# A change to a kernel

A Trainium2 kernel in raw Bass. Each change is traced through the code before it is run; then its result is given, and at the end why.

## The inputs

From the reference program:

~~~python
D_MODEL = 2048
BATCH = 1
SEQ = 512
DEPTH = 1
CHUNK = 64
HEAD_DIM = 64
SWA_Q_HEADS = D_MODEL // 128
SWA_KV_HEADS = SWA_Q_HEADS // 4
SWA_WINDOW = 128
SWA_WINDOW_CHUNKS = SWA_WINDOW // CHUNK
SB_HEADS = D_MODEL // 128
SB_BLOCK = 128
N_MEM = 256
X_HEADS = 4
X_HEAD_DIM = 128
FFN_HIDDEN = -(-8 * D_MODEL // 768) * 256
ROPE_THETA = 10000.0
NORM_EPS = 1e-6
NEG_INF = -1e30
SWA_Q_W = SWA_Q_HEADS * HEAD_DIM
SWA_KV_W = SWA_KV_HEADS * HEAD_DIM
SB_W = SB_HEADS * HEAD_DIM
IN_SPLITS = (SWA_Q_W, SWA_Q_W + SWA_KV_W, SWA_Q_W + 2 * SWA_KV_W,
             SWA_Q_W + 2 * SWA_KV_W + SB_W, SWA_Q_W + 2 * SWA_KV_W + 2 * SB_W)
IN_WIDTH = SWA_Q_W + 2 * SWA_KV_W + 3 * SB_W
kernel_name = "hybrid_swa_sink_stickbreaking_gated_block"
_drawn_inputs = setup_inputs
def setup_inputs(seed: int = 0) -> dict:
    key = jax.random.key(seed)
    ks = jax.random.split(key, 24)
    f32 = jnp.float32
    def w(k, shape, fan_in):
        return jax.random.normal(k, shape, f32) * (fan_in ** -0.5)
    def gain(k, shape):
        return 1.0 + 0.02 * jax.random.normal(k, shape, f32)
    x = jax.random.normal(ks[0], (BATCH, SEQ, D_MODEL), f32)
    mem = jax.random.normal(ks[1], (BATCH, N_MEM, D_MODEL), f32)
    offset = jax.random.randint(ks[2], (BATCH, 1), 0, 4096, dtype=jnp.int32)
    positions = (jnp.arange(SEQ, dtype=jnp.int32)[None, :] + offset).astype(jnp.int32)
    return {
        "x": x,
        "mem": mem,
        "positions": positions,
        "norm_mix_g": gain(ks[3], (DEPTH, D_MODEL)),
        "w_in": w(ks[4], (DEPTH, D_MODEL, IN_WIDTH), D_MODEL),
        "sinks": 0.5 * jax.random.normal(ks[5], (DEPTH, SWA_Q_HEADS), f32),
        "w_branch_a": w(ks[6], (DEPTH, SWA_Q_W, D_MODEL), SWA_Q_W),
        "w_branch_b": w(ks[7], (DEPTH, SB_W, D_MODEL), SB_W),
        "w_gate": w(ks[8], (DEPTH, D_MODEL, 2 * D_MODEL), D_MODEL),
        "b_gate": 0.02 * jax.random.normal(ks[9], (DEPTH, 2 * D_MODEL), f32),
        "w_out": w(ks[10], (DEPTH, D_MODEL, D_MODEL), D_MODEL),
        "norm_cross_g": gain(ks[11], (DEPTH, D_MODEL)),
        "norm_mem_g": gain(ks[12], (DEPTH, D_MODEL)),
        "w_xq": w(ks[13], (DEPTH, D_MODEL, X_HEADS * X_HEAD_DIM), D_MODEL),
        "w_xkv": w(ks[14], (DEPTH, D_MODEL, 2 * X_HEADS * X_HEAD_DIM), D_MODEL),
        "w_xo": w(ks[15], (DEPTH, X_HEADS * X_HEAD_DIM, D_MODEL), X_HEADS * X_HEAD_DIM),
        "norm_ffn_g": gain(ks[16], (DEPTH, D_MODEL)),
        "w_gu": w(ks[17], (DEPTH, D_MODEL, 2 * FFN_HIDDEN), D_MODEL),
        "w_down": w(ks[18], (DEPTH, FFN_HIDDEN, D_MODEL), FFN_HIDDEN),
        "final_norm_g": gain(ks[19], (D_MODEL,)),
    }
def setup_inputs(seed=0):
    import zlib
    import numpy as np
    out = dict(_drawn_inputs(seed))
    spreads = {}
    factors = {'norm_mix_g': 6.066,
     'sinks': 8.0,
     'b_gate': 8.0,
     'norm_cross_g': 8.0,
     'norm_mem_g': 8.0,
     'norm_ffn_g': 4.146,
     'final_norm_g': 2.915}
    for name, (base, spread) in spreads.items():
        noise = np.random.default_rng([zlib.crc32(name.encode()), seed]).standard_normal(out[name].shape)
        drawn = base * np.exp(spread * noise) if base else spread * noise
        out[name] = __import__('jax').numpy.asarray(drawn.astype(out[name].dtype))
    for name, factor in factors.items():
        out[name] = (out[name] * factor).astype(out[name].dtype)
    return out
~~~

## The kernel

This version passes the check below. Parts that the changes do not touch are left out, as marked.

~~~python
import numpy as np
from contextlib import ExitStack, contextmanager
import concourse.bass as bass
from concourse import mybir
P = 128
D = 2048
S = 512
KT = D // P
HD = 64
HALF = HD // 2
SWA_HEADS, SWA_KV = D // 128, D // 128 // 4
SWA_W, KV_W = SWA_HEADS * HD, SWA_KV * HD
# ... lines 13 to 17 left out
FFN = -(-8 * D // 768) * 256
UK = 8
RING = 4
AHEAD = RING - 1
GROUP = 4
GROUPS = FFN // P // GROUP
# ... lines 24 to 37 left out
DIRECT = 2
MIXES = (FFN // P - DIRECT) // 2
MIX_UNITS = 8
U_MIX = U_FFN + 4 * DIRECT
U_DOWN = U_MIX + MIX_UNITS * MIXES
# ... lines 43 to 54 left out
SH = S // 2
PIECES = [(m, slice(0, S)) for m in range(WHOLE)] + [(m, slice(SH * h, SH * (h + 1))) for h in range(2)
# ... lines 57 to 59 left out
SCALED = [(0, 0, 4), (0, 4, 8), (0, 8, 12), (0, 12, 16), (1, 0, 4), (1, 4, 8), (1, 8, 12), (1, 12, 14), (1, 14, 16)]
# ... lines 61 to 69 left out
ROPED_FOR = tuple(max(ROPED.index(f"q{2 * d + 1}"), ROPED.index(f"k{2 * d // 4}")) + 1 for d in range(DUOS))
ROTATED = ((3, 4), (5, 6), (8, 9))
SB_OFF = (0, 512, 1024, 896)
SB_LEN = tuple(S - P * j for j in range(QT))
SB_COLS = sum(SB_LEN)
ROUND = float(3 << 22)
TWO_PI = (6.28125, 0.0019350051879882812, float(2 * np.pi - 6.28125 - 0.0019350051879882812))
PI_DOWN = 3.1415925
MERGED_EARLY = 6
WARMING = 12
B11, B12, B21, B22 = ((slice(UK * k, UK * (k + 1)), slice(S // 2 * t, S // 2 * (t + 1)))
                      for k in range(2) for t in range(2))
# ... lines 82 to 92 stand in the diff
    def at(self, k=0):
        v = self.n + k
        for i, stride in self.loops:
            v = i * stride + v
        return v
    def add(self, k=1):
        self.n += k
@contextmanager
def repeat(eng, times, strides):
    with eng.Fori(0, times) as i:
        began = [(t, t.n, s) for t, s in strides]
# ... lines 104 to 110 left out
def block_kernel(nc, w, xT, xN, memT, params, rope_const, pos, out):
    F32, F32R, BF16, I32 = mybir.dt.float32, mybir.dt.float32r, mybir.dt.bfloat16, mybir.dt.int32
    ALU, ACT, AX = mybir.AluOpType, mybir.ActivationFunctionType, mybir.AxisListType
    ctx = ExitStack()
    with ctx:
        def sb(name, shape, dt, stack=ctx):
            return stack.enter_context(nc.sbuf_tensor(name, shape, dt))
        def sem(name):
            return ctx.enter_context(nc.semaphore(name))
# ... lines 120 to 132 left out
        over_lo, over_hi = (over[:, n, :, :] for n in range(2))
# ... lines 134 to 158 left out
        with ExitStack() as a:
            sb("place_of_t_hi", [P, KT, S], F32, a)
            cg = sb("cg", [P, 2, S], F32, a)
            cu = sb("cu", [P, 2, S], F32, a)
# ... lines 163 to 176 left out
        with ExitStack() as a:
            mem = sb("mem", [P, KT, NM], F32, a)
        with ExitStack() as a:
            kx = sb("kx", [P, XH, NM], F32, a)
            vx = sb("vx", [P, 2, XH * XD], F32, a)
            s_x = sb("s_x", [P, 4, NM], F32, a)
            pt_x = sb("pt_x", [P, 2, S], F32, a)
        gt, sg = cg[:, 0, :], cu[:, 0, :]
        va_t = tuple(pr[0][:, 4 * n:4 * n + 4, :].rearrange("p a b -> p (a b)") for n in range(2))
        pos_t = qa[:, 0:S]
        gate_b, gate_a = (scaled, vt), (pos_t, rb)
# ... lines 188 to 194 stand in the diff
        half_done = sem("half_done")
        acc_free = sem("acc_free")
        par_in, pos_in, mem_in = sem("par_in"), sem("pos_in"), sem("mem_in")
        x_in = [sem(f"x_in{n}") for n in range(KT // X_TILES)]
        const_ready = sem("const_ready")
        x_tokens_in = [sem(f"x_tokens_in{t}") for t in range(QT)]
        token_squared, diag_ready, rstd_in = sem("token_squared"), sem("diag_ready"), sem("rstd_in")
        h_hi, h_lo = sem("h_hi"), sem("h_lo")
        mg_hi, mg_lo = sem("mg_hi"), sem("mg_lo")
        mem_hi, mem_lo = sem("mem_hi"), sem("mem_lo")
        cross_squared, cross_summed = sem("cross_squared"), sem("cross_summed")
# ... lines 206 to 211 left out
        u_ready, a_ready, a_hi_done, a_lo_done = (sem(n) for n in ("u_ready", "a_ready", "a_hi_done", "a_lo_done"))
        o_hi_done = sem("o_hi_done")
        ps_free = sem("ps_free")
        qk_hi_done, qk_lo_done = sem("qk_hi_done"), sem("qk_lo_done")
        tr_done, v_hi_done, va_ready = sem("tr_done"), sem("v_hi_done"), sem("va_ready")
        sig_ready, mix_ready = sem("sig_ready"), sem("mix_ready")
        ang_ready, trig_ready = sem("ang_ready"), sem("trig_ready")
        rot_ready, qa_ready = sem("rot_ready"), sem("qa_ready")
        s_done, max_ready, exp_ready, prob_ready = (sem(n) for n in ("s_done", "max_ready", "exp_ready", "prob_ready"))
        ptr_done, pt_ready = sem("ptr_done"), sem("pt_ready")
        hid_hi, hid_lo = sem("hid_hi"), sem("hid_lo")
        gate_stored, up_stored = sem("gate_stored"), sem("up_stored")
        mix_in = [sem(f"mix_in{n}") for n in range(4)]
        gate_scaled, up_scaled, sig_made, hid_mixed = (sem(n) for n in ("gate_scaled", "up_scaled", "sig_made", "hid_mixed"))
        direct_out = sem("direct_out")
        hid_in = [sem(f"hid_in{n}") for n in range(2)]
        x_spilled = [sem(f"x_spilled{n}") for n in range(2)]
        x_back = [sem(f"x_back{n}") for n in range(KT // X_TILES)]
        x_gained, t_made, t_hi_done, t_lo_done = (sem(n) for n in ("x_gained", "t_made", "t_hi_done", "t_lo_done"))
        sums_made = sem("sums_made")
        gated, hid_made, products_read = sem("gated"), sem("hid_made"), sem("products_read")
        products_done = sem("products_done")
        gate_t = nc.dram_tensor("gate_t", (FFN // P // 2, P, 2, S), F32).ap()
        up_t = nc.dram_tensor("up_t", (FFN // P // 2, P, 2, S), F32).ap()
        x_spill = nc.dram_tensor("x_spill", (P, KT, S), F32).ap()
        piece_done, gained = sem("piece_done"), sem("gained")
        out_ready, stored = sem("out_ready"), sem("stored")
        act_step, dve_step = sem("act_step"), sem("dve_step")
# ... lines 240 to 259 left out
        def hid_tile(slot, k):
            return act_tile(UK + GROUP * slot + k)
        def mix_raw(n):
            if n % 4 >= 2:
                return (over_lo, over_hi)[n % 4 - 2][:, 0:UK, SH:S]
            return raw[:, 2 * (n % 4):2 * (n % 4) + 2, :].rearrange("p r (b c) -> p (r b) c", b=4)
        def mix_half(hi, n):
            if n % 3 == 0:
                return (wm_hi if hi else wm_lo)[:]
            ring = (w_hi if hi else w_lo)[:].rearrange("p r (b c) -> p (r b) c", b=4)
            return ring[:, 7 * (n % 3 - 1):7 * (n % 3), :]
        def hid_part(slot, b):
            return slice(UK + GROUP * slot + b, UK + GROUP * slot + b + 2)
        def sig_tmp(b):
            return (cg, cu)[b // 2][:]
# ... lines 275 to 284 stand in the diff
        block = ctx.enter_context(nc.Block())
        @block.sync
        def _(sp):
            def weights(n):
                if n >= RING:
                    sp.wait_ge(lo_done, n - RING + 1)
                sp.dma_start(raw[:, n % RING, :], w[n, :, :]).then_inc(raw_in[n % RING], 16)
            def features(c):
                part = slice(X_TILES * c, X_TILES * (c + 1))
                sp.dma_start(x[:, part, :], xT[:, part, :]).then_inc(x_in[c], 16)
            def tokens(t):
                sp.dma_start(x_tokens[:, t, :], xN[:, t, :]).then_inc(x_tokens_in[t], 16)
# ... lines 297 to 314 left out
            def ring(first, end):
                with sp.Fori(first, end) as i:
                    for s in range(RING):
                        sp.wait_ge(lo_done, i * RING + (s - RING + 1))
                        sp.dma_start(raw[:, s, :], w[i * RING + s, :, :]).then_inc(raw_in[s], 16)
            ring(2, U_OUT // RING + 1)
            sp.wait_ge(unit_done, U_OUT)
            for n in range(U_OUT + RING, U_OUT + 2 * RING):
                for c in range(2 * (n % RING), 2 * (n % RING) + 2):
                    part = slice(X_TILES * c, X_TILES * (c + 1))
                    sp.dma_start(x[:, part, :], xT[:, part, :]).then_inc(x_in[c], 16)
                sp.wait_ge(lo_done, n - RING + 1)
                sp.dma_start(raw[:, n % RING, :], w[n, :, :]).then_inc(raw_in[n % RING], 16)
            sp.wait_ge(mix_ready, KT)
            sp.dma_start(mem[:], memT).then_inc(mem_in, 16)
            ring(U_OUT // RING + 2, U_XO // RING)
            def spill(c):
                part = slice(X_TILES * c, X_TILES * (c + 1))
                sp.wait_ge(acc_free, A_XO + X_TILES * (c + 1))
                sp.dma_start(x_spill[:, part, :], x[:, part, :]).then_inc(x_spilled[c // 2 % 2], 16)
# ... lines 335 to 337 left out
                    spill(n - U_XO - 7)
                if n == U_XO + 13:
                    spill(7)
                    break
            for n in range(U_XO + 14, U_MIX):
                weights(n)
            for n in range(MIX_UNITS * MIXES):
                if n == 2:
                    sp.wait_ge(unit_done, U_MIX - 1)
                elif n != 3:
# ... lines 348 to 360 stand in the diff
                sp.dma_start(x[:, part, :], x_spill[:, part, :]).then_inc(x_back[c], 16)
            def late_weights(n):
                sp.wait_ge(lo_done, U_DOWN - 3 if n < 2 else U_DOWN - 2 if n < 4 else U_DOWN + n - RING + 1)
                sp.dma_start(raw[:, n % RING, :], w[U_DOWN + n, :, :]).then_inc(raw_in[n % RING], 16)
            for n in range(4):
# ... lines 366 to 373 stand in the diff
            for c in range(4, 8):
                x_in_again(c)
            for n in range(5, UNITS - U_DOWN):
                late_weights(n)
                g, at = divmod(n - 5, KT // 2)
                if at == 0 and g and g + 1 < GROUPS:
                    sp.wait_ge(unit_done, U_DOWN + KT // 2 * g)
                    hidden_in(g + 1)
            for n, (h, first, end) in enumerate(SCALED):
                tiles_, cols = slice(first, end), slice(SH * h, SH * (h + 1))
                sp.wait_ge(out_ready, n + 1)
                sp.dma_start(out[tiles_, :, cols].rearrange("m p s -> p m s"), x[:, tiles_, cols]).then_inc(stored, 16)
            sp.wait_ge(stored, 16 * len(SCALED))
        @block.gpsimd
        def _(pool):
            step = Tally()
            def link(ins):
                ins.then_inc(sq_ready, 1)
                step.add()
                pool.wait_ge(sq_ready, step.at())
# ... lines 394 to 404 left out
            def squares(tile, tmp, total):
                link(nc.gpsimd.tensor_tensor(tmp, tile, tile, ALU.mult))
# ... lines 407 to 423 left out
                    .then_inc(cross_summed, 1)
                pool.wait_ge(cross_summed, m + 1)
            for n in range(MIX_UNITS * MIXES):
                part = mix_raw(n)
                pool.wait_ge(mix_in[n % 4], 16 * (n // 4 + 1))
                link(nc.gpsimd.tensor_tensor(part[:, 4, :], part[:, 0, :], part[:, 1, :], ALU.subtract))
                link(nc.gpsimd.tensor_tensor(part[:, 5:7, :], part[:, 0:5:4, :],
                                             part[:, 3:4, :].broadcast_to([P, 2, 2 * P]), ALU.add))
                nc.gpsimd.tensor_tensor(part[:, 7, :], part[:, 2, :], part[:, 6, :], ALU.subtract).then_inc(sums_made, 1)
            for g in range(1, GROUPS):
# ... lines 434 to 440 stand in the diff
        @block.scalar
        def _(act):
            act.dma_start(par[:], params).then_inc(par_in, 16)
            hd, step, pair, out_no, tr = Tally(), Tally(), Tally(), Tally(), Tally()
            def link(ins):
                ins.then_inc(act_step, 1)
                step.add()
                act.wait_ge(act_step, step.at())
            converted = Tally()
            def convert(ahead=RING - 1):
                s = converted.n % RING
                loop = [(i, st // RING) for i, st in converted.loops]
                turn = converted.n // RING + 1 - (MIX_UNITS * MIXES // RING if converted.n >= U_DOWN else 0)
                for i, st in loop:
                    turn = i * st + turn
                act.wait_ge(raw_in[s], turn * 16)
                if converted.loops or converted.n >= RING:
                    act.wait_ge(unit_done, converted.at(-ahead))
                nc.scalar.activation(w_hi[:, s, :], raw[:, s, :], ACT.Copy).then_inc(hi_done, 1)
                converted.add()
            def units(n=1):
                for _ in range(n):
                    convert()
# ... lines 464 to 468 left out
            convert()
# ... lines 470 to 556 left out
            def gates(gate_tiles, first, merge=lambda first, n: None):
                def turn(m):
                    units(2)
                    out_no.add(2)
                    for b in range(2):
                        units(2)
                        sigmoid(gate_tiles[b], m + (b + 2 + first))
# ... lines 564 to 598 left out
            swa = Tally()
# ... lines 600 to 656 left out
            def merged_high(first, n):
                act.wait_ge(unit_done, U_OUT - 2)
                for m in range(first, first + n):
# ... lines 660 to 669 left out
            for half, dst in ((0, act_hi), (1, act2_hi)):
                with repeat(act, 2, [(converted, 4), (out_no, 4)]) as i:
                    for b in range(4):
                        units()
                        x_high(dst[:, i * 4 + b, :], i * 4 + (b + UK * half), G_CROSS)
            act.wait_ge(unit_done, U_X)
            act.wait_ge(mem_in, 16)
            def mem_high(first, n):
                for m in range(first, first + n):
# ... lines 679 to 744 left out
            def store_gate(p):
                act.dma_start(gate_t[p, :, :, :], cg[:]).then_inc(gate_stored, 16)
            def store_up(p):
                act.dma_start(up_t[p, :, :, :], cu[:]).then_inc(up_stored, 16)
            def direct_copy(dst):
                act.wait_ge(unit_done, U_FFN + 2 * (out_no.n - A_FFN + 1))
                out_no.add()
                nc.scalar.activation(dst, acc[(out_no.n - 1) % 2][:], ACT.Copy).then_inc(acc_free, 1)
            def hidden_high(slot, b):
                part = hid_part(slot, b)
                act.wait_ge(hid_mixed, mixed_no.at(1))
                mixed_no.add()
# ... lines 757 to 767 stand in the diff
            x_gain([*range(4), *range(UK, UK + 4)])
            act.wait_ge(x_spilled[1], 64)
            x_gain([*range(4, UK), *range(UK + 4, KT)])
            act.wait_ge(cross_summed, KT)
            direct_copy(cg[:, 0, :])
            units()
            std(4, ps[0], rstd, S)
            nc.scalar.preload_act_table_set("sigmoid_and_others")
            mixed_high(0)
            units()
            mixed_high(1)
            units()
            direct_copy(cu[:, 0, :])
            units()
            mix_convert()
            direct_copy(cg[:, 1, :])
            mix_convert()
            direct_copy(cu[:, 1, :])
            act.wait_ge(acc_free, A_DOWN)
            store_gate(0)
# ... lines 788 to 797 stand in the diff
                    act.wait_ge(products_read, READ_STEPS * (2 * p - 1))
# ... lines 799 to 807 stand in the diff
                    convert(2)
# ... lines 809 to 815 stand in the diff
                    store_up(p)
                if not last:
                    mix_convert(2)
            def group(slot):
                units(2)
                sigmoid_high(slot, 0)
                units(2)
                sigmoid_high(slot, 2)
                units()
                hidden_high(slot, 0)
# ... lines 826 to 838 left out
            def final_std(h):
                cols = slice(SH * h, SH * (h + 1))
# ... lines 841 to 843 left out
            with repeat(act, (GROUPS - 1) // 2, [(converted, KT), (mixed_no, 4), (sig_no, 4)]):
# ... lines 845 to 857 left out
        def _(dve):
            hd, step, pair, out_no, tr, sig = Tally(), Tally(), Tally(), Tally(), Tally(), Tally()
            converted, swa, hid = Tally(), Tally(), Tally()
            def link(ins):
                ins.then_inc(dve_step, 1)
                step.add()
                dve.wait_ge(dve_step, step.at())
            def units(n=1):
                for _ in range(n):
                    s = converted.n % RING
                    dve.wait_ge(hi_done, converted.at(1))
                    nc.vector.tensor_tensor(w_lo[:, s, :], raw[:, s, :], f(w_hi[:, s, :]), ALU.subtract)\
                        .then_inc(lo_done, 1)
                    converted.add()
# ... lines 872 to 875 left out
            unit = Tally()
# ... lines 877 to 880 left out
            def scale_out(dst, k=2):
                unit.add(k)
                dve.wait_ge(unit_done, unit.at())
                nc.vector.tensor_tensor(dst, output()[:], rstd[:], ALU.mult).then_inc(acc_free, 1)
# ... lines 885 to 889 left out
            h = Tally()
            def x_low(dst, hi, m, gain):
                dve.wait_ge(h_hi, h.at(1))
                nc.vector.scalar_tensor_tensor(dst, x[:, m, :], par[:, bass.ds(m + gain, 1)], f(hi),
                                               ALU.mult, ALU.subtract).then_inc(h_lo, 1)
# ... lines 895 to 905 left out
            for t in range(QT):
                last = nc.vector.tensor_scalar(diag[:, P * t:P * (t + 1)], ident[:], token_stat[:, 2, t:t + 1], None,
                                               ALU.mult)
            last.then_inc(diag_ready, 1)
            units(2)
            def z_out(n):
                dve.wait_ge(z_done, hd.at(1 + n))
                nc.vector.scalar_tensor_tensor(zb[n][:], ps[n][:, 0:SB_COLS], HD ** -0.5, sb_mask[:],
                                               ALU.mult, ALU.add).then_inc(zb_ready, 1)
# ... lines 915 to 918 left out
            def running_sum(n):
                dve.wait_ge(p_ready, hd.at(1 + n))
                for at, length in zip(SB_OFF, SB_LEN):
                    cols = slice(at, at + length)
                    last = nc.vector.tensor_tensor_scan(pf[n][:, cols], ones[:, 0:1].broadcast_to([P, length]),
                                                        pf[n][:, cols], 0.0, ALU.mult, ALU.add)
# ... lines 925 to 936 left out
            qk = Tally()
# ... lines 938 to 990 left out
            nc.vector.tensor_tensor(scaled[:], ps[1][:, 0:S], rstd[:], ALU.mult).then_inc(acc_free, 1)
# ... lines 992 to 1004 left out
            mixed = Tally()
            def gates(gate_tiles, first_pass):
                def branches(m, last=False):
                    for b in range(2):
# ... lines 1009 to 1017 left out
                        nc.vector.tensor_tensor(dst if first_pass else g, output()[:], g, ALU.mult)\
# ... lines 1019 to 1041 left out
            def merged_low(first, n):
                for m in range(first, first + n):
# ... lines 1044 to 1049 left out
            link(nc.vector.tensor_scalar(sin_t[:], sin_t[:], rc[:, 0:1], None, ALU.mult))
            link(nc.vector.tensor_scalar(pos_t, sin_t[:], 1 / (2 * np.pi), None, ALU.mult))
            link(nc.vector.tensor_scalar(pos_t, pos_t, ROUND, None, ALU.add))
            link(nc.vector.tensor_scalar(pos_t, pos_t, -ROUND, None, ALU.add))
            for c in TWO_PI:
                link(nc.vector.scalar_tensor_tensor(sin_t[:], pos_t, -c, sin_t[:], ALU.mult, ALU.add))
            link(nc.vector.tensor_scalar(cos_t[:], sin_t[:], np.pi / 2, None, ALU.add))
            link(nc.vector.tensor_scalar(pos_t, cos_t[:], np.pi, -2 * np.pi, ALU.is_gt, ALU.mult))
# ... lines 1058 to 1060 left out
            def rope(r):
# ... lines 1062 to 1072 left out
                link(nc.vector.tensor_tensor(dst, chunks(output()), chunks(cos_t), ALU.mult))
                nc.vector.tensor_tensor(rb[:], rb[:], sin_t[:], ALU.mult).then_inc(acc_free, 1)
# ... lines 1075 to 1080 left out
            def swa_max(d, hf):
# ... lines 1082 to 1087 left out
                for n in range(2):
                    sink = SINK + 2 * d + n
                    last = nc.vector.tensor_scalar(st[:, 0, 4 * n:4 * n + 4], st[:, 0, 4 * n:4 * n + 4],
                                                   HD ** -0.5, par[:, sink:sink + 1], ALU.mult, ALU.max)
                link(last)
                link(nc.vector.tensor_scalar(st[:, 1, :], st[:, 0, :], -1.0, None, ALU.mult))
# ... lines 1094 to 1098 left out
            def swa_prob(d, hf):
# ... lines 1100 to 1103 left out
                nc.vector.tensor_tensor(pr[hf][:], ps[hf][:, 0:2 * S].rearrange("p (b k) -> p b k", b=8),
                                        st[:, 5, :].unsqueeze(2).broadcast_to([P, 8, P]), ALU.mult)\
# ... lines 1106 to 1120 left out
            link(nc.vector.scalar_tensor_tensor(sin_t[:], sin_t[:], rc[:, 1:2], rstd[:], ALU.mult, ALU.mult))
            link(nc.vector.tensor_tensor(cos_t[:], cos_t[:], rstd[:], ALU.mult))
# ... lines 1123 to 1173 left out
            for half, hi, lo in ((0, act_hi, act_lo), (1, act2_hi, act2_lo)):
                with repeat(dve, 2, [(converted, 4), (unit, 4), (out_no, 4), (h, 4)]) as i:
                    for b in range(4):
# ... lines 1177 to 1179 left out
                        add_out(i * 4 + (b + UK * half))
                        x_low(lo[:, i * 4 + b, :], hi[:, i * 4 + b, :], i * 4 + (b + UK * half), G_CROSS)
            def mem_low(first, n):
                for m in range(first, first + n):
                    dve.wait_ge(mem_hi, m + 1)
                    nc.vector.scalar_tensor_tensor(mem_lo_v[:, m, :], mem[:, m, :], par[:, G_MEM + m:G_MEM + m + 1],
                                                   f(mem_hi_v[:, m, :]), ALU.mult, ALU.subtract).then_inc(mem_lo, 1)
# ... lines 1187 to 1193 left out
            def kv_out(dst):
                unit.add(2)
                dve.wait_ge(unit_done, unit.at())
                nc.vector.tensor_tensor(dst, output()[:, 0:NM], mem_stat[:], ALU.mult).then_inc(acc_free, 1)
# ... lines 1198 to 1205 left out
            def x_max(n):
# ... lines 1207 to 1209 left out
                nc.vector.tensor_scalar(stat_x[:, 1, :], stat_x[:, 0, :], -XD ** -0.5, None, ALU.mult)\
                    .then_inc(max_ready, 1)
            def x_prob(n):
                dve.wait_ge(exp_ready, swa.at(1))
                link(nc.vector.reciprocal(stat_x[:, 0, :], stat_x[:, 2, :]))
                nc.vector.tensor_tensor(s_x[:], s_x[:], stat_x[:, 0, :].unsqueeze(2).broadcast_to([P, 4, NM]),
                                        ALU.mult).then_inc(prob_ready, 1)
# ... lines 1217 to 1259 left out
            half = Tally(KT // 2)
            def mixed_sums(c):
                b11, b12, b21, b22 = (x[:, UK * k + 4 * c:UK * k + 4 * c + 4, SH * t:SH * (t + 1)]
# ... lines 1263 to 1273 left out
            def mix_low(n=1):
                for _ in range(n):
                    i = converted.n - U_MIX
                    dve.wait_ge(hi_done, converted.n + 1)
                    nc.vector.tensor_tensor(mix_half(False, i), mix_raw(i)[:, 1:8, :], f(mix_half(True, i)),
                                            ALU.subtract).then_inc(lo_done, 1)
                    converted.add()
            def hidden_low(slot, b):
                part = hid_part(slot, b)
                dve.wait_ge(hid_hi, hid.at(1))
                nc.vector.tensor_tensor(act_lo[:, part, :], over_lo[:, part, :], f(act_hi[:, part, :]), ALU.subtract)\
                    .then_inc(hid_lo, 1)
                hid.add()
            def read_products(g, dst, between=lambda: None):
                n = g % 2
                out = blocks(dst[:])
                def freed(ins):
# ... lines 1291 to 1293 left out
                def half(i, h):
                    return bank(n, i)[:, SH * h:SH * (h + 1)]
                def added(to, base, product, told=link):
                    link(nc.vector.tensor_tensor(to, product(1), base, ALU.add))
                    told(nc.vector.tensor_tensor(to, product(0), to, ALU.add))
                both_tiles = [P, 2, SH]
                dve.wait_ge(products_done, len(TOLD) * g + 1)
                link(nc.vector.tensor_copy(out[:, 1, :], half(0, 1)))
                link(nc.vector.tensor_tensor(out[:, 1, :], half(0, 0), out[:, 1, :], ALU.add))
                dve.wait_ge(products_done, len(TOLD) * g + 2)
                added(out[:, 0:4:3, :], out[:, 1:2, :].broadcast_to(both_tiles), lambda h: two_banks(0, h), freed)
                dve.wait_ge(products_done, len(TOLD) * g + 3)
# ... lines 1306 to 1315 stand in the diff
                if 1 <= i < ALL_DONE - 1 and i != FIRST_DONE - 1:
                    dve.wait_ge(squared, i + 1)
                    if i > 1:
                        dve.wait_ge(squares_added, i - 1 - (i >= FIRST_DONE))
                    cols = PIECES[i][1]
                    nc.vector.tensor_tensor(sq_sum[:, cols], sq_sum[:, cols], square_tmp[i % 2][:, cols], ALU.add)\
                        .then_inc(squares_added, 1)
            def add_piece(i):
                m, cols = PIECES[i]
                dve.wait_ge(piece_done, i - WHOLE + 1)
# ... lines 1326 to 1328 left out
                nc.vector.tensor_tensor(x[:, m, cols], x[:, m, cols], src[:, 0:SH], ALU.add).then_inc(acc_free, 1)
                add_final_square(i - 1)
            def final_rstd(h):
                cols = slice(SH * h, SH * (h + 1))
# ... lines 1333 to 1335 left out
            def final_scale(n):
                h, first, end = SCALED[n]
                tiles_, cols = slice(first, end), slice(SH * h, SH * (h + 1))
                last = max(i for i, (m, part) in enumerate(PIECES) if first <= m < end
                           and part in (slice(0, S), cols))
                dve.wait_ge(gained, last + 1)
                nc.vector.tensor_tensor(x[:, tiles_, cols], x[:, tiles_, cols],
                                        rstd[:, cols].unsqueeze(1).broadcast_to([P, end - first, SH]), ALU.mult)\
                    .then_inc(out_ready, 1)
            def down(m, last=False, first=False, between=lambda: None):
                if not (first and m == 0):
                    units()
                if first:
                    dve.wait_ge(x_back[m // X_TILES], 16)
                dve.wait_ge(half_done, half.at(1))
                add_out(m)
                if last:
                    add_final_square(m - 1)
                between()
                dve.wait_ge(unit_done, unit.at(1))
                add_out(m + 1)
                if last:
                    add_final_square(m)
                unit.add()
                half.add()
                if first and m == 0:
                    units()
            units()
            mixed_sums(0)
            units()
            mixed_sums(1)
            units()
            mixed_low(0)
            units()
            mixed_low(1)
            units()
            unit.add(4 * DIRECT)
            out_no.add(2 * DIRECT)
            mix_low()
# ... lines 1375 to 1406 stand in the diff
                def times_rstd(over_, b, told):
                    tiles_ = over_[:, hid_part(slot, b), :]
                    nc.vector.tensor_tensor(tiles_, tiles_, both, ALU.mult).then_inc(told, 1)
                def next_group(n):
                    if n == 1:
                        dve.wait_ge(hid_in[slot], arrived[slot].at(64))
                        arrived[slot].add(64)
                    if n in (1, 3):
                        times_rstd(over_lo, n - 1, gate_scaled)
                    elif n in (2, 4):
                        times_rstd(over_hi, n - 2, up_scaled)
# ... lines 1418 to 1424 stand in the diff
            middle(1, True)
            middle(0)
            with repeat(dve, (GROUPS - 3) // 2, per_group):
                middle(1)
                middle(0)
            for n in range(WHOLE // 2):
                down(2 * n, last=True)
            for i in range(WHOLE, FIRST_DONE + 1):
                if i == WHOLE + 2:
                    units()
                add_piece(i)
# ... lines 1436 to 1446 left out
        def _(pe):
            u, out_no, hd, tr, swa = Tally(), Tally(), Tally(), Tally(), Tally()
            half, hid = Tally(), Tally()
# ... lines 1450 to 1467 left out
            def two_outputs(ready=None, value=None, tile=act2_tile, banks=None):
                s = u.n % RING
                pe.wait_ge(lo_done, u.at(1))
                order = [(n, k) for n in range(2) for k in range(GROUP)]
                if ready:
                    pe.wait_ge(ready, value)
                    order.remove((0, GROUP - 1))
                    order.insert(GROUP + 1, (0, GROUP - 1))
                dst = {}
                for n, k in order:
# ... lines 1478 to 1481 left out
                    if ready and (n, k) == (0, GROUP - 1):
                        pe.wait_ge(ready, value + 1)
                    ah, al = tile(k)
                    wh, wl = (t[:, s, P * (GROUP * n + k):P * (GROUP * n + k + 1)] for t in (w_hi, w_lo))
                    nc.tensor.matmul(dst[n], wh, ah, start=k == 0, stop=False)
                    nc.tensor.matmul(dst[n], wh, al, start=False, stop=False)
                    last = nc.tensor.matmul(dst[n], wl, ah, start=False, stop=k == GROUP - 1)
                    if k == GROUP - 1:
# ... lines 1490 to 1531 left out
            v_out_no = Tally(4)
# ... lines 1533 to 1538 left out
            def sb_last():
# ... lines 1540 to 1544 left out
                unit(dst, first, True, False)
# ... lines 1546 to 1551 left out
            def sb_body():
# ... lines 1553 to 1557 left out
                unit(dst, first, True, False)
# ... lines 1559 to 1563 left out
                unit(dst, first, True, False)
# ... lines 1565 to 1568 left out
            first, second = ([act_tile(UK * n + k) for k in range(UK)] for n in range(2))
# ... lines 1570 to 1657 left out
            fill = Tally()
            def filler():
                if fill.n % 2 == 0:
                    fill_dst.append(output()[:])
                unit(fill_dst[-1], second if fill.n % 2 else first, fill.n % 2 == 0, fill.n % 2 == 1)
# ... lines 1663 to 1676 left out
            assert fill.n == sum(FILLERS)
# ... lines 1678 to 1685 left out
            for b in range(4):
                unit(output()[:], first, True, True, (lambda k: (mg_lo, k + 1)) if b == 0 else None)
# ... lines 1688 to 1759 left out
            def mix_unit(g, c):
# ... lines 1761 to 1763 left out
                for at, (w_block, kind, (ks, toks)) in enumerate(PRODUCTS):
                    dst = bank(g % 2, at)
                    if c == 0 and g and at in FREED_BY:
                        pe.wait_ge(products_read, READ_STEPS * (g - 1) + FREED_BY[at])
# ... lines 1768 to 1771 left out
                    for j in range(2):
                        last = nc.tensor.matmul(dst[:, SH:S], lo[:, w_block, P * j:P * (j + 1)],
                                                src[:, 1, ks.start + 2 * c + j, toks], start=False,
                                                stop=c == 3 and j == 1)
                    if c == 3 and at in TOLD:
                        last.then_inc(products_done, 1)
                last.then_inc(unit_done, 1)
                u.add()
            def mix_groups():
                for g in range(2 * MIXES):
# ... lines 1782 to 1785 left out
            def down(slot, value, last=False, banks=None):
                pe.wait_ge(hid_lo, value)
                two_outputs(tile=lambda k: hid_tile(slot, k), banks=banks)
                for _ in range((WHOLE if last else KT) // 2 - 1):
                    two_outputs(tile=lambda k: hid_tile(slot, k))
            def final_stat(h):
                cols = slice(SH * h, SH * (h + 1))
# ... lines 1793 to 1798 left out
            def pieces():
                for i in range(WHOLE, ALL_DONE):
# ... lines 1801 to 1813 left out
                    for k in range(GROUP):
                        ah, al = (t[:, cols] for t in hid_tile((GROUPS - 1) % 2, k))
                        wh, wl = (t[:, s, P * (GROUP * b + k):P * (GROUP * b + k + 1)] for t in (w_hi, w_lo))
                        nc.tensor.matmul(dst[:, 0:SH], wh, ah, start=k == 0, stop=False)
                        nc.tensor.matmul(dst[:, 0:SH], wh, al, start=False, stop=False)
                        last = nc.tensor.matmul(dst[:, 0:SH], wl, ah, start=False, stop=k == GROUP - 1)
# ... lines 1820 to 1829 left out
            split = Tally(2)
            down(0, split.at(), banks=(READ_STEPS * (2 * MIXES - 2) + 1, READ_STEPS * (2 * MIXES - 1) + 1))
            split.add(2)
            with repeat(pe, (GROUPS - 3) // 2, [(u, KT), (out_no, 2 * KT), (split, 4)]):
                for slot in (1, 0):
                    down(slot, split.at())
                    split.add(2)
            down(1, split.at())
            split.add(2)
            down(0, split.at(), last=True)
# ... lines 1840 to 1850 left out
def quarters(first, second):
    lower, upper = ([m[D // 2 * k:D // 2 * (k + 1)].reshape(UK // 2, 2, P, P) for m in (first, second)]
# ... lines 1853 to 1860 left out
def gates_and_branches(w_gate, w_branch):
    gates, branches = ([stream(columns(w, m)) for m in range(KT)] for w in (w_gate, w_branch))
    parts = gates[:2]
    for m in range(0, KT, 2):
        parts += branches[m:m + 2] + gates[m + 2:m + 4]
    return parts
def weight_stream(w_in, w_gate, w_a, w_b, w_out, w_xq, w_xkv, w_xo, w_gu, w_down):
# ... lines 1868 to 1870 left out
    parts = [stream(columns(m, 0))[n:n + 1] for n in range(2) for m in (qb, kb, vb)]
    parts += [stream(columns(m, p)) for p in range(1, PAIRS) for m in (qb, kb, vb)]
    parts += gates_and_branches(w_gate[:, D:], w_b)
    parts += [stream(columns(va, 0)), stream(columns(va, 1))]
    parts += [stream(columns({"k": ka, "q": qa}[name[0]], int(name[1]))) for name in ROPED]
    parts += gates_and_branches(w_gate[:, :D], w_a)
    parts += [stream(w_out, True), stream(w_xq[:, :XD]), stream(w_xkv), stream(w_xq[:, XD:]), stream(w_xo)]
    for t in range(DIRECT):
        parts += [stream(columns(w_gu, t)), stream(columns(w_gu, FFN // P + t))]
    for t in range(DIRECT, FFN // P, 2):
        parts += [quarters(columns(w_gu, at + t), columns(w_gu, at + t + 1)) for at in (0, FFN // P)]
    width = GROUP * P
    rows = w_down.reshape(FFN // P // 2, 2 * P, D)[ORDER].reshape(FFN, D)
    parts += [stream(rows[width * g:width * (g + 1)]) for g in range(GROUPS)]
    return np.concatenate(parts)
# ... lines 1886 to 1917 left out
~~~

## The check

Each version is built for the chip and then run in the instruction-level simulator with its race detector on. The run must end, and the outputs must be finite and agree with the reference within bounds. A version can fail by a data race, a semaphore race, a deadlock, NaN or inf, wrong values, a read of memory that it has not written, or a refusal by the build. The simulator fills memory that was never written with NaN and refuses most reads of bytes that still belong to an earlier tile.

## Change 1, to the kernel above

~~~diff
--- before.py
+++ after.py
@@ -82,11 +82,12 @@
 T2, T1, T4, T3 = B11, B12, B21, B22
 W11, W12, W22, S3, S1, S2, S4 = range(7)
 PRODUCTS = ((W11, "b", B11), (W12, "b", B21), (S2, "t", T2), (S1, "t", T1), (S3, "t", T3), (S4, "b", B22), (W22, "t", T4))
-READ_STEPS = 4
-FREED_BY = {1: 1, 3: 2, 5: 3, 6: 4}
-TOLD = (0, 2, 4, 5)
-INLINE = 2
-ORDER = [*range(1, MIXES + 1), 0]
+READ_STEPS = 3
+FREED_BY = {1: 1, 3: 2, 5: 3}
+TOLD = (0, 2, 4)
+INLINE = 10, 11
+ORDER = [*INLINE, *(p for p in range(1, MIXES + 1) if p not in INLINE), 0]
+UPS_STORED = [1 + sum(q not in INLINE for q in range(1, p + 1)) for p in range(MIXES + 1)]
 class Tally:
     def __init__(self, n=0):
         self.n, self.loops = n, []
@@ -188,7 +189,8 @@
         diag = sq_sum
         square_tmp = (gt, sg)
         acc = [ctx.enter_context(nc.psum_tensor(f"acc{n}", [P, S], F32)) for n in range(2)]
-        ps = [ctx.enter_context(nc.psum_tensor(f"ps{n}", [P, 3 * S], F32)) for n in range(2)]
+        both_ps = ctx.enter_context(nc.psum_tensor("ps", [P, 6 * S], F32))
+        ps = [both_ps[:, 3 * S * n:3 * S * (n + 1)] for n in range(2)]
         raw_in = [sem(f"raw_in{n}") for n in range(RING)]
         hi_done, lo_done = sem("hi_done"), sem("lo_done")
         unit_done = sem("unit_done")
@@ -275,10 +277,9 @@
         def bank(n, i):
             if i == 0:
                 return acc[n][:]
-            t, b = ((0, 0), (0, 1), (1, 0), (1, 1), (0, 2), (1, 2))[i - 1]
-            return ps[t][:, S * b:S * (b + 1)]
+            return both_ps[:, S * (i - 1):S * i]
         def two_banks(t, h):
-            return ps[t][:, 0:2 * S].rearrange("p (a s) -> p a s", a=2)[:, :, SH * h:SH * (h + 1)]
+            return both_ps[:, 2 * S * t:2 * S * (t + 1)].rearrange("p (a s) -> p a s", a=2)[:, :, SH * h:SH * (h + 1)]
         def swa_rows(d, hf, n):
             rows, bank = slice(HD * n, HD * n + HD), slice(S * n, S * (n + 1))
             return (rows, slice(2 * d, 2 * d + 2), slice(2 * P * hf, 2 * P * (hf + 1))), (rows, bank)
@@ -348,13 +349,13 @@
                     sp.wait_ge(lo_done, U_MIX + (-2, 0)[n] if n < 2 else U_MIX + n - 3)
                 sp.dma_start(mix_raw(n)[:, 0:4, :], w[U_MIX + n, :, :].rearrange("p (b c) -> p b c", b=4))\
                     .then_inc(mix_in[n % 4], 16)
-            def hidden_in(g):
-                for b in range(0, GROUP, 2):
+            def hidden_in(g, parts=range(0, GROUP, 2)):
+                for b in parts:
                     p = ORDER[2 * g + b // 2]
                     sp.wait_ge(gate_stored, 16 * (p + 1))
                     sp.dma_start(over_lo[:, hid_part(g % 2, b), :], gate_t[p, :, :, :]).then_inc(hid_in[g % 2], 16)
                     if g:
-                        sp.wait_ge(up_stored, 16 * (p - INLINE + 1 if p else 1))
+                        sp.wait_ge(up_stored, 16 * UPS_STORED[p])
                         sp.dma_start(over_hi[:, hid_part(g % 2, b), :], up_t[p, :, :, :]).then_inc(hid_in[g % 2], 16)
             def x_in_again(c):
                 part = slice(X_TILES * c, X_TILES * (c + 1))
@@ -366,8 +367,8 @@
                 late_weights(n)
             for c in range(4):
                 sp.wait_ge(unit_done, U_DOWN - 3 + c)
-                if c == 1:
-                    hidden_in(0)
+                if c < 2:
+                    hidden_in(0, [2 * c])
                 x_in_again(c)
             hidden_in(1)
             late_weights(4)
@@ -434,7 +435,7 @@
                 for b in range(0, GROUP, 2):
                     tiles_ = hid_part(g % 2, b)
                     hidden = over_lo[:, tiles_, :]
-                    pool.wait_ge(sig_made, INLINE + 2 * (g - 1) + b // 2 + 1)
+                    pool.wait_ge(sig_made, len(INLINE) + 2 * (g - 1) + b // 2 + 1)
                     link(nc.gpsimd.tensor_tensor(hidden, hidden, sig_tmp(b), ALU.mult))
                     pool.wait_ge(up_scaled, 2 * (g - 1) + b // 2 + 1)
                     nc.gpsimd.tensor_tensor(hidden, hidden, over_hi[:, tiles_, :], ALU.mult).then_inc(hid_mixed, 1)
@@ -757,11 +758,11 @@
                 nc.scalar.activation(act_hi[:, part, :], over_lo[:, part, :], ACT.Copy).then_inc(hid_hi, 1)
             def sigmoid_high(slot, b):
                 act.wait_ge(gate_stored, 16 * (MIXES + 1))
-                act.wait_ge(up_stored, 16 * (MIXES - INLINE + 1))
+                act.wait_ge(up_stored, 16 * UPS_STORED[MIXES])
                 act.wait_ge(gate_scaled, sig_no.at(1))
                 nc.scalar.activation(sig_tmp(b), over_lo[:, hid_part(slot, b), :], ACT.Sigmoid).then_inc(sig_made, 1)
                 sig_no.add()
-            mixed_no, sig_no = Tally(), Tally(INLINE)
+            mixed_no, sig_no = Tally(), Tally(len(INLINE))
             units()
             act.wait_ge(h_lo, 3 * KT)
             act.wait_ge(x_spilled[0], 64)
@@ -788,10 +789,10 @@
             store_up(0)
             mix_convert(3)
             for p in range(1, MIXES + 1):
-                inline, last = p <= INLINE, p == MIXES
+                inline, last = p in INLINE, p == MIXES
                 mix_convert()
                 if inline:
-                    act.wait_ge(gate_scaled, p)
+                    act.wait_ge(gate_scaled, INLINE.index(p) + 1)
                     nc.scalar.activation(cu[:], cg[:], ACT.Sigmoid).then_inc(sig_made, 1)
                 mix_convert()
                 if not inline:
@@ -799,9 +800,10 @@
                     store_gate(p)
                 if last:
                     mix_convert()
-                    convert(1)
-                    act.wait_ge(hid_in[0], 32)
                     for b in range(0, GROUP, 2):
+                        if b:
+                            convert(1)
+                        act.wait_ge(hid_in[0], 8 * b + 16)
                         nc.scalar.activation(act_hi[:, hid_part(0, b), :], over_lo[:, hid_part(0, b), :], ACT.Copy)\
                             .then_inc(hid_hi, 1)
                     convert(1)
@@ -809,7 +811,7 @@
                 else:
                     mix_convert(4)
                 if inline:
-                    act.wait_ge(hid_made, p)
+                    act.wait_ge(hid_made, INLINE.index(p) + 1)
                     store_gate(p)
                 else:
                     act.wait_ge(products_read, READ_STEPS * 2 * p)
@@ -1306,10 +1308,8 @@
                 added(out[:, 1:3, :], out[:, 3:4, :].broadcast_to(both_tiles), lambda h: two_banks(1, h))
                 added(out[:, 3, :], out[:, 2, :], lambda h: half(3, h), freed)
                 between()
-                dve.wait_ge(products_done, len(TOLD) * g + 4)
-                added(out[:, 1, :], out[:, 1, :], lambda h: half(5, h), freed)
                 dve.wait_ge(unit_done, U_MIX + 4 * (g + 1))
-                added(out[:, 2, :], out[:, 2, :], lambda h: half(6, h), freed)
+                added(out[:, 1:3, :], out[:, 1:3, :], lambda h: two_banks(2, h), freed)
             read = Tally()
             both = rstd[:].unsqueeze(1).broadcast_to([P, 2, S])
             def add_final_square(i):
@@ -1375,32 +1375,33 @@
             rstd_of(4, rstd, S)
             mix_low(4)
             for p in range(1, MIXES + 1):
-                inline, last = p <= INLINE, p == MIXES
+                inline, last = p in INLINE, p == MIXES
                 dve.wait_ge(gate_stored, 16 * p)
                 read_products(2 * p - 2, cg)
                 mix_low()
                 if inline:
-                    dve.wait_ge(up_stored, 16)
+                    dve.wait_ge(up_stored, 16 * UPS_STORED[p - 1])
                     nc.vector.tensor_tensor(cg[:], cg[:], both, ALU.mult).then_inc(gate_scaled, 1)
                 mix_low()
                 if inline:
-                    dve.wait_ge(sig_made, p)
+                    dve.wait_ge(sig_made, INLINE.index(p) + 1)
                     link(nc.vector.tensor_tensor(cg[:], cg[:], cu[:], ALU.mult))
-                    link(nc.vector.tensor_tensor(cg[:], cg[:], both, ALU.mult))
                 mix_low()
                 if last:
+                    hidden_low(0, 0)
                     units()
-                    hidden_low(0, 0)
                     hidden_low(0, 2)
                 else:
                     mix_low()
-                dve.wait_ge(up_stored, 16 * (max(0, p - INLINE - 1) + 1))
+                dve.wait_ge(up_stored, 16 * UPS_STORED[p - 1])
                 read_products(2 * p - 1, cu, units if last else lambda: None)
                 if inline:
-                    nc.vector.tensor_tensor(cg[:], cg[:], cu[:], ALU.mult).then_inc(hid_made, 1)
-                if last:
-                    units()
-                else:
+                    mix_low()
+                    link(nc.vector.tensor_tensor(cg[:], cg[:], cu[:], ALU.mult))
+                    mix_low()
+                    nc.vector.tensor_tensor(cg[:], cg[:], both, ALU.mult).then_inc(hid_made, 1)
+                    mix_low(2)
+                elif not last:
                     mix_low(4)
             unit.add(MIX_UNITS * MIXES)
             def middle(slot, first=False):
@@ -1418,7 +1419,7 @@
                     elif n in (5, 6):
                         hidden_low(slot, 2 * (n - 5))
                 for n in range(KT // 2):
-                    down(2 * n, first=first, between=lambda: next_group(n))
+                    down(2 * n, first=first, between=units if first and n == 0 else lambda: next_group(n))
             arrived = Tally(32), Tally()
             per_group = [(converted, KT), (unit, KT), (out_no, 2 * KT), (half, KT), (hid, GROUP), (arrived[0], 64),
                          (arrived[1], 64)]
~~~

### Trace

1. The diff, in order.
 - Constants: `READ_STEPS` 3, `FREED_BY {1:1,3:2,5:3}`, `TOLD (0,2,4)`, `INLINE = 10, 11`, a new `ORDER`, a new table `UPS_STORED`.
 - PSUM: `both_ps` [P, 6*S] replaces two `ps` tensors; `ps[n]` become slices of it.
 - `bank` and `two_banks` are remapped.
 - SP: `hidden_in` takes `parts`; the up wait uses `UPS_STORED`. `hidden_in(0, [2*c])` runs at c = 0 and 1, not both parts at c = 1.
 - Pool: `sig_made` offset `len(INLINE)`.
 - ACT: `sigmoid_high`, `sig_no`, inline indices, and the last trip's `hid_in[0]` wait splits into 16 and 32.
 - DVE: the last two products are added together; inline multiplications, `hidden_low(0, 0)` and `units` move; `middle` gives `units` as `between` for n = 0.

2. Constants. FFN = 22*256 = 5632, so 44 tiles, GROUPS = 11, MIXES = 21, and 168 mix units in 42 groups of 4. `ORDER` = 10, 11, 1..9, 12..21, 0: 22 distinct entries for 11 groups of two. `UPS_STORED[0]` = 1, [9] = [10] = [11] = 10, [12] = 11, [21] = 20. Nineteen mixed pairs plus pair 0 store an up tile: 20. The host's `rows` uses the same `ORDER`, so the permutation closes.

3. PSUM. acc takes 2 banks and both_ps 6*2 KiB = 6 banks, together 8. `bank(n, i)` is bank i-1 of both_ps; `two_banks(0)` = products 1,2, `two_banks(1)` = 3,4, `two_banks(2)` = 5,6. The new addition puts product 5 into `out[:, 1]` and product 6 into `out[:, 2]`, as the two removed additions did. Each instruction has one PSUM input, and the base is SBUF, so it is legal.

4. Can PE overwrite a bank being read? For group g, PE waits at product 1 for 3(g-1)+1, at 3 for +2, at 5 for +3. The three `freed` calls follow the reads of 1,2; of 3,4 and 3 again; and of 5,6. For g = 1 the values are 1, 2, 3; for g = 20: 58, 59, 60; for g = 41: 121, 122, 123. Product 0 alternates acc[g%2]; group g-1's last wait already covered all of g-2. DVE waits 3g+1, 3g+2, 3g+3 and then `unit_done` U_MIX+4(g+1), which rides on the last matmul of c = 3; MATMULs complete in program order by the Trainium skill's TensorE page. This closes. The body of `freed` is left out, but its name and count match.

5. Inline pairs. At p = 10 DVE waits `gate_stored` 160 (pairs 0..9) and `up_stored` 160 (10 stores) before `gate_scaled`, so ACT's sigmoid may overwrite `cu`. `gate_scaled`, `sig_made` and `hid_made` use index+1 = 1, then 2. At p = 11 the up count is again 160. At p = 12, `UPS_STORED[11]` = 10. At p = 1, now stored, ACT waits `products_read` 3 and then stores; DVE's up wait is 16. In `sigmoid_high`, `sig_no` starts at 2, and both inline scalings have already counted 2 in `gate_scaled`. Counts close.

6. Could moving mix_low before hid_made hang? DVE makes 3+1+1+1 = 6 low conversions in the trip before `hid_made`. ACT makes 1+1+4 = 6 high ones before waiting `hid_made`. The sixth is supplied, and total DVE conversions are 8. The product cg*cu is linked before the final multiplication by `both`. No cycle.

7. Last trip, p = 21. Before the loop ACT has 5 conversions; 20 trips add 160; three more give 168 before it touches `hid_in[0]`. DVE likewise has 168 mix_low before `hidden_low(0, 0)`. Then DVE makes `units` for U_DOWN, another in `read_products`, the third in `down(0)`'s `between`, the fourth at its end. `next_group(0)` does nothing, so replacing it loses nothing. ACT's first `convert(1)` waits unit_done U_DOWN-1, and its second U_DOWN; PE reaches both from conversions already made. No hang.

8. Is the earlier load of tiles 8,9 safe? SP waits unit_done U_DOWN-3, group 41's c = 0. The matmul reads `ks.start + 2 * c + j`; at c = 0 that is tiles 0,1 or 8,9. Part b = 0 covers 8:10 and b = 2 covers 10:12, loaded after c = 1. `act_hi` writes follow those loads, so the tile indices agree. `mix_raw` uses over_lo tiles 0:8 only. This closes for the printed accesses.

9. What does ACT's `act.wait_ge(hid_in[0], 8 * b + 16)` prove at b = 0? It waits for 16. Both loads increment the same semaphore: `over_lo[:, hid_part(g % 2, b), :], gate_t[p...]).then_inc(hid_in[g % 2], 16)` for pair 10, then for pair 11. If the second were issued only after the first had landed, 16 would be unambiguous.

10. SP between the two: c = 0 waits unit_done U_DOWN-3, waits gate_stored 176, issues load one, issues `x_in_again(0)`; c = 1 waits unit_done U_DOWN-2, waits gate_stored 192, issues load two. No wait on `hid_in[0]` stands between. Does unit_done U_DOWN-2 imply load one? That is PE's unit U_DOWN-3, group 41's c = 1. It needs lo_done for mix units, all converted before ACT's wait (step 7), and products_read up to 123, from group 40, read by DVE at the start of the trip. Nothing there depends on `hid_in[0]`. gate_stored 192 was reached when pair 11 was stored, long before.

11. So both loads can be in flight. The Trainium skill's DMA page says a load's 16 increments come from engines finishing independently, that issuing on one queue gives no completion order, and that with two DMAs in flight on one semaphore a wait for the first's count can be filled by early completions of the second. Here 8 from load one and 8 from load two pass the wait while half of tiles 8,9 is missing, and ACT then copies them into `act_hi`. The old wait for 32 was the sum of both and had no such ambiguity. The later `arrived` waits (32+64 for slot 0, 64 for slot 1) take whole totals.

12. Remaining places: `hidden_in(1)` takes pairs 1 and 2 with up counts 32 and 48, on the other semaphore. PE's `down(0)` waits 3*40+1 = 121 and 3*41+1 = 124, the first step of groups 40 and 41, which frees acc[0] and acc[1]. Both close.

13. Weighing: the bank remap, product counts, inline order and conversions all close. One fault remains: the wait for 16 on `hid_in[0]` can be met by a mixture of two unordered DMAs' increments. The missing order exists on every schedule, although the data may usually arrive in time. A race detector should report the semaphore wait itself, ahead of any wrong data. The forecast is a semaphore race at `hid_in[0]`.

Verdict before the run: it fails with a semaphore race (chance of passing: 10 in 100).

### Result

The version failed with a semaphore race.

~~~text
SemaphoreRace: Activation (I-4278) waits for semaphore $186 hid_in0 >= 16, which can be met by SP (I-578) (incremented it to 16) and also by SP (I-582) (incremented it to 32): on hardware the wait may pass after either.
~~~

## Trying a fix

Steps 9 to 11 found this. The Activation wait I-4278 is `8 * b + 16` at b = 0; SP I-578 and I-582, taking `hid_in0` to 16 and 32, are the loads of `[2 * c]`. The second load must be issued only after the first has landed.

~~~diff
--- before.py
+++ after.py
@@ -369,4 +369,6 @@
                 sp.wait_ge(unit_done, U_DOWN - 3 + c)
                 if c < 2:
+                    if c:
+                        sp.wait_ge(hid_in[0], 16)
                     hidden_in(0, [2 * c])
                 x_in_again(c)
~~~

The second load's increments now come after all 16 of the first, so ACT's wait for 16 proves tiles 8 and 9. Totals stay 32, then 96, so `arrived` still fits. SP's new wait depends only on a load already issued and on nothing ACT does later, so no cycle arises. The remaining risk is a second fault behind this one, in left-out lines or in the early `act_hi` writes. Chance of passing: 85 in 100.

The patched version passed the check.

The patched version passes, so no second fault showed in the simulator; it was not run on a chip. The patch cures the fault but orders more than needed: the overlap of the two group-0 loads is given up, and SP's following DMAs queue behind the wait. "The second load must be issued only after the first has landed" is too strong: a semaphore per load would also do.

## Why change 1 failed

The Trainium skill's DMA page decides it: the engines of a DMA finish independently, so two DMAs in flight on one semaphore can together fill a threshold meant for the first. Where a wait counts a DMA's increments, as here, an increment that it did not count is safe only if it is ordered after that wait or after the increments that the wait counted. The kernel before the change waited for 32, the sum of both loads. By the same page a chip could be harmed too: ACT could copy parts of tiles 8:10 before they land (not run).

The trace in hindsight. Steps 9 to 11 decided it, and the message confirms them. Step 4 leaned on the left-out body of `freed`, and step 8 on printed accesses only, with the definition of `src` left out. The patched version passes with the PSUM bank map, the three-step counts and the inline order of steps 3 to 7 unchanged, which settles those for the simulator only. The trace named no second fault.

To carry over. When one wait for the total of several DMAs is split into waits for each, check whether the DMAs share a semaphore and can be in flight together. If they can, either give each its own semaphore and rebase later counts on the old one, or issue the later DMA only after a wait for the earlier one's full count.
